# A change to a kernel

A Trainium2 kernel in Tile. Each change is traced through the code before it is run; then its result is given, and at the end why.

## The inputs

From the reference program:

~~~python
D_MODEL = 1024
BATCH = 1
SEQ = 2048
DEPTH = 1
DEC_BATCH = 1
DEC_SEQ = 64
PAST_LEN = 1024
CHUNK = 64
D_POOL = D_MODEL // 2
N_POOL_GROUPS = 4
POOL_GROUP = D_POOL // N_POOL_GROUPS
POOL_WINDOWS = (2, 4, 8, 16)
POOL_BUF = max(POOL_WINDOWS) - 1
D_LSTM = D_MODEL - D_POOL
N_HEADS = 4
HEAD_DIM = D_LSTM // N_HEADS
D_MIX = D_POOL + D_LSTM
D_IN = D_POOL + 4 * D_LSTM + 2 * N_HEADS
D_FF = 2816
CONV_W = 3
CONV_BUF = CONV_W - 1
EPS = 1e-6
kernel_name = 'hymba_pool_mlstm_convffn_stream'
_drawn_inputs = setup_inputs
def setup_inputs(seed: int = 0) -> dict:
    key = jax.random.key(seed)
    ks = jax.random.split(key, 32)
    f32 = jnp.float32
    nrm = lambda k, s, sc: jax.random.normal(k, s, f32) * sc
    b_i = nrm(ks[0], (DEPTH, N_HEADS), 0.1)
    b_f = jnp.linspace(3.0, 6.0, N_HEADS, dtype=f32)[None, :] + nrm(ks[1], (DEPTH, N_HEADS), 0.1)
    return {
        'x_prompt': nrm(ks[2], (BATCH, SEQ, D_MODEL), 1.0),
        'x_sample': nrm(ks[3], (DEC_BATCH, DEC_SEQ, D_MODEL), 1.0),
        'state_pool': nrm(ks[4], (DEPTH, DEC_BATCH, POOL_BUF, D_POOL), 1.0),
        'state_mlstm_C': nrm(ks[5], (DEPTH, DEC_BATCH, N_HEADS, HEAD_DIM, HEAD_DIM), 0.1),
        'state_mlstm_n': nrm(ks[6], (DEPTH, DEC_BATCH, N_HEADS, HEAD_DIM), 0.1),
        'state_mlstm_m': jax.random.uniform(ks[7], (DEPTH, DEC_BATCH, N_HEADS), f32, 0.0, 1.0),
        'state_conv': nrm(ks[8], (DEPTH, DEC_BATCH, CONV_BUF, 2 * D_FF), 1.0),
        'c_prompt': nrm(ks[9], (BATCH, D_MODEL), 1.0),
        'c_sample': nrm(ks[10], (DEC_BATCH, D_MODEL), 1.0),
        'w_ada': nrm(ks[11], (DEPTH, D_MODEL, 6 * D_MODEL), 0.5 * D_MODEL ** -0.5),
        'b_ada': nrm(ks[12], (DEPTH, 6 * D_MODEL), 0.01),
        'g_norm1': 1.0 + nrm(ks[13], (DEPTH, D_MODEL), 0.05),
        'w_in': nrm(ks[14], (DEPTH, D_MODEL, D_IN), D_MODEL ** -0.5),
        'b_gate': jnp.concatenate([b_i, b_f], -1),
        'w_pool': nrm(ks[15], (DEPTH, N_POOL_GROUPS, POOL_GROUP, POOL_GROUP), POOL_GROUP ** -0.5),
        's_pool': 1.0 + nrm(ks[16], (DEPTH, D_POOL), 0.05),
        'g_head': 1.0 + nrm(ks[17], (DEPTH, D_LSTM), 0.05),
        'w_out': nrm(ks[18], (DEPTH, D_MIX, D_MODEL), D_MIX ** -0.5),
        'g_norm2': 1.0 + nrm(ks[19], (DEPTH, D_MODEL), 0.05),
        'w_up': nrm(ks[20], (DEPTH, D_MODEL, 2 * D_FF), D_MODEL ** -0.5),
        'w_conv': nrm(ks[21], (DEPTH, CONV_W, 2 * D_FF), CONV_W ** -0.5),
        'b_conv': nrm(ks[22], (DEPTH, 2 * D_FF), 0.01),
        'w_down': nrm(ks[23], (DEPTH, D_FF, D_MODEL), D_FF ** -0.5),
        'g_final': 1.0 + nrm(ks[24], (D_MODEL,), 0.05),
    }
def setup_inputs(seed=0):
    import zlib
    import numpy as np
    out = dict(_drawn_inputs(seed))
    spreads = {}
    factors = {'state_pool': 3.271,
     'state_mlstm_m': 7.52,
     's_pool': 5.561,
     'g_head': 8.0,
     'b_conv': 34.177,
     'state_conv': 4.354}
    for name, (base, spread) in spreads.items():
        noise = np.random.default_rng([zlib.crc32(name.encode()), seed]).standard_normal(out[name].shape)
        drawn = base * np.exp(spread * noise) if base else spread * noise
        out[name] = __import__('jax').numpy.asarray(drawn.astype(out[name].dtype))
    for name, factor in factors.items():
        out[name] = (out[name] * factor).astype(out[name].dtype)
    return out
~~~

## The kernel

This version passes the check below. Parts that the changes do not touch are left out, as marked.

~~~python
from contextlib import ExitStack
import numpy as np
import concourse.bass as bass
import concourse.tile as tile
from concourse import mybir
from concourse._compat import with_exitstack
F32 = mybir.dt.float32
F32R = mybir.dt.float32r
AF = mybir.ActivationFunctionType
ALU = mybir.AluOpType
PSUM = bass.MemoryType.PSUM
DRAM = bass.MemoryType.DRAM
P = 128
D = 1024
KD = D // P
TP, TS = 2048, 64
NTOK = TP + TS
GT = 512
NG = TP // GT
TMAX = GT + TS
# ... lines 21 to 24 left out
NE = 3
# ... lines 26 to 30 left out
NH = 4
VC = (256, 264)
# ... lines 33 to 41 left out
BN = ("B11", "B21", "T2", "T3", "B22", "T1", "T4")
V_G1, V_G2, V_GF, V_SP, V_GH = 0, 8, 16, 24, 28
V_BC, V_WC, V_BA, V_CP, V_SC = 32, 76, 208, 256, 272
NV = 360
# ... lines 46 to 49 left out
def tile_layer(ctx: ExitStack, tc: tile.TileContext, xT, vecs, cst, rst, rowv, w_mod, w_ada, w_qkou, w_v, w_pool,
               w_out, w_up, w_down, st_C, st_pool, yT, o_pool, o_C, o_m, o_conv):
    nc = tc.nc
    act, dve, pool, pe = nc.scalar, nc.vector, nc.gpsimd, nc.tensor
    cp = ctx.enter_context(tc.tile_pool(name="cp", bufs=1))
    wp = ctx.enter_context(tc.tile_pool(name="wp", bufs=WB))
    pd = ctx.enter_context(tc.tile_pool(name="pd", bufs=1))
    large, small, third = [ctx.enter_context(tc.tile_pool(name=nm, bufs=b, space=PSUM))
                           for nm, b in (("pl", 4), ("ps", 2), ("pt", 2))]
    turn = {"mm": [large] * 4, "m2": [small, small, third, third]}
    def bank(nm, shape=(P, 512)):
        q = turn[nm]
        q.append(q.pop(0))
        return q[-1].tile(list(shape), F32, tag="bank", name=nm)
    dr = ctx.enter_context(tc.tile_pool(name="dr", bufs=1, space=DRAM))
    def mm_ps():
        return bank("mm")
    def m2_ps():
        return bank("m2")
    rctx, actx = ExitStack(), ExitStack()
    fctx = ctx.enter_context(ExitStack())
    sp = rctx.enter_context(tc.tile_pool(name="sp", bufs=5, side="right"))
    mx = rctx.enter_context(tc.tile_pool(name="mx", bufs=KD, side="right"))
    hp = actx.enter_context(tc.tile_pool(name="hp", bufs=KD))
# ... lines 74 to 80 stand in the diff
            try:
                next(q[0])
                return
# ... lines 84 to 90 stand in the diff
    UE = 16 + GT + 16 + TS
    def big(tile):
        return tile.bitcast(F32).rearrange("p a t -> p (a t)")
    def beside(pool_of, tag, k):
        t = pool_of.tile([P, 2 * TMAX], F32R, tag=tag, name=f"{tag}{k}")
        return t.rearrange("p (a t) -> p a t", a=2)
    def gap(pool_of, n):
        pool.memset(pool_of.tile([P, n], F32, tag=f"gap{n}", name=f"gap{n}", bufs=1), 0.0)
    gap(mx, SET)
# ... lines 100 to 102 left out
    V = cp.tile([P, NV], F32, tag="V", name="V")
    nc.sync.dma_start(out=V, in_=vecs)
# ... lines 105 to 121 left out
    GH = cp.tile([P, NH], F32, tag="GH", name="GH")
# ... lines 123 to 126 left out
    def raw_tile():
        return wp.tile([P, WN], F32, tag="raw", name="raw", bufs=RB)
# ... lines 129 to 134 left out
    def ada(m, first):
# ... lines 136 to 138 left out
        def load(i):
            if first:
                if i % 2 == 0 and i < len(todo):
                    w = a1.tile([P, 4, 256], F32, tag="w4", name="w4", bufs=5).rearrange("p (a b) c -> p a (b c)", a=2)
                    for d in range(2):
                        got[i + d] = w[:, d]
                        tc.keep_in_program_order(nc.sync.dma_start(out=w[:, d], in_=src[i + d]))
            elif i < len(todo):
                got[i] = raw_tile()[:, :512]
                nc.sync.dma_start(out=got[i], in_=src[i])
        lead = 4 if first else 3
        for i in range(lead):
            load(i)
        yield
        accs = []
        for i, (j, k) in enumerate(todo):
            if k == 0:
                acc = [a1.tile([P, 512], F32, tag="acc", name="acc", bufs=4) for _ in range(2)]
                accs += acc
            w = got.pop(i)
            for s in range(2):
                if k == 0:
                    dve.tensor_scalar(out=acc[s], in0=w, scalar1=CA[:, k, s:s + 1], scalar2=None, op0=ALU.mult)
                else:
                    dve.scalar_tensor_tensor(out=acc[s], in0=w, scalar=CA[:, k, s:s + 1], in1=acc[s],
                                             op0=ALU.mult, op1=ALU.add)
            load(i + lead)
            yield
        yield
        pt = m2_ps()
        for c, acc in enumerate(accs):
            pe.matmul(pt[32 * c:32 * c + 32, :], ones[:, 0:32], acc, start=True, stop=True)
        MR = scr()
# ... lines 172 to 174 left out
        pt = m2_ps()
        for n in range(4):
            pe.transpose(pt[:, n * P:(n + 1) * P], MR[:, n * P:(n + 1) * P], ident)
        for j in range(2):
            bia = V[:, V_BA + m * 8 + 4 * j:V_BA + m * 8 + 4 * j + 4]
# ... lines 180 to 185 left out
    def scale_cols(G, v0, m, k0, n):
        dve.scalar_tensor_tensor(out=G[:, k0:k0 + n], in0=MOD[:, m, k0:k0 + n], scalar=1.0,
                                 in1=V[:, v0 + k0:v0 + k0 + n].unsqueeze(2).broadcast_to([P, n, 2]),
                                 op0=ALU.add, op1=ALU.mult)
# ... lines 190 to 192 left out
    for g in range(NG):
# ... lines 194 to 197 left out
        o.blks = [(0, 256), (256, 576)] if o.last else [(0, GT)]
        o.segs = [(0, GT, 0)] + ([(GT, TMAX, 1)] if o.last else [])
        o.chunks = [(c * P, P, 0) for c in range(4)] + ([(GT, TS, 1)] if o.last else [])
        o.tsegs = [(0, 4, P, 0)] + ([(4, 5, TS, 1)] if o.last else [])
        o.pieces = []
        for bi, (lo, hi) in enumerate(o.blks):
            for (a, b, s) in o.segs:
                l, h = max(lo, a), min(hi, b)
                if l < h:
                    o.pieces.append((bi, l - lo, h - lo, l, h, s))
        groups.append(o)
# ... lines 209 to 214 stand in the diff
        out = []
        for c in (0, n // 2):
            w = n // 2
            new = (key, c) not in place_of
            kept = hl_kept[place_of.setdefault((key, c), len(place_of)), :, :, :w]
            out.append((src[:, c:c + w], w, OUT, kept) if new else (kept, w, WHOLE, None))
        return out
    for g in range(NG):
        rows = [[halves((hv, kh), w_v[hv][kh], 4 * VC[hv]) for kh in (0, 1)] for hv in (1, 0)]
        for kh in (0, 1):
            stream += [u for two in zip(rows[0][kh], rows[1][kh]) for u in two] if g == 0 else []
        stream += [u for hv in rows for kh in hv for u in kh] if g else []
        for hd in range(NH):
            for b in (4, 8, 12):
                stream += halves(b + hd, w_qkou[b + hd], 1024)
# ... lines 230 to 236 stand in the diff
    KEPT = (WS2, WS1)
    def down_order(nf):
        out = [(n, k) for n in range(NE - 1) for k in range(nf - 2)] + [(n, nf - 2) for n in range(NE - 1)]
        out += [(NE - 1, k) for k in range(nf - 1)] + [(n, nf - 1) for n in range(NE)]
        return out + [(n, k) for n in range(NE, KD) for k in range(nf)]
    def up_unit(f, i):
        return w_up[NF + f if i > 1 else f, :, (i % 2) * 512:(i % 2) * 512 + 512]
    wsplit = dr.tile([NF, len(KEPT), P, 2, 512], F32, tag="wsplit", name="wsplit")
    def sum_unit(g, f, i):
# ... lines 246 to 249 left out
    for g in range(NFG):
        for (f0, f1_) in PARTS:
            late = []
            for f in range(f0, f1_):
                stream += [(up_unit(f, 0), 512), (up_unit(f, 1), 512)] + late
                stream += [sum_unit(g, f, i) for i in (WS2, WS3, WS4, WS1)]
# ... lines 256 to 259 left out
            for i, (n, k) in enumerate(order):
                if i == f1_ - f0 - 2:
                    stream += late
                c = f0 + k // 4 * 4
                if k % 4 == 0 or (n, c) not in seen:
                    seen.add((n, c))
                    d = min(c + 4, f1_)
                    stream.append((w_down[n, :, c * P:d * P], (d - c) * P, OUT, None, ends and n >= NE))
# ... lines 268 to 270 left out
    class Unit:
        state = 0
        w = raw = None
        def home(self):
            if self.stays:
                return pair_of(spare[0].tile([P, XT], F32R, tag="hx", name="wt", bufs=2 * len(BN)), 512, 512)
            return wt_tile(self.n)
    def issue():
        u = Unit()
        src, u.n, place, u.keep, u.stays = stream[pos[0]] + (OUT, None, False)[len(stream[pos[0]]) - 2:]
        u.at = pos[0]
        if place == OUT:
            u.raw = raw_tile()
            nc.sync.dma_start(out=u.raw[:, :u.n], in_=src)
        else:
# ... lines 286 to 289 left out
            else:
                u.raw = u.w.bitcast(F32)[:, 1]
                nc.sync.dma_start(out=u.raw[:, :u.n], in_=src)
        pos[0] += 1
        pend.append(u)
    def work_out(u, upto=2):
        if u.state == 0 and upto > 0:
            if u.w is None:
                u.w = u.home()
            act.activation(u.w[:, 0, :u.n], u.raw[:, :u.n], AF.Copy)
            u.state = 1
        if u.state == 1 and upto > 1:
            dve.tensor_tensor(out=u.w[:, 1, :u.n], in0=u.raw[:, :u.n], in1=u.w[:, 0, :u.n].bitcast(F32), op=ALU.subtract)
# ... lines 303 to 306 left out
    def pump():
        while True:
            for i, u in enumerate(pend[:ahead[1]]):
                if u.w is not None or live[0] < ahead[2] or u.stays:
                    work_out(u, 2 if i < ahead[1] - ahead[3] else 1)
            if (pos[0] >= len(stream) or len(pend) >= ahead[0] or live[0] >= ahead[2]
# ... lines 313 to 316 left out
    def get_unit():
        if not pend:
            issue()
        u = pend.pop(0)
# ... lines 321 to 323 left out
    class Row:
        def __init__(self):
            self.units = []
        def at(self, i):
# ... lines 328 to 332 left out
    HIGHS = ((0, 0), (1, 0), (0, 1))
    quiet = []
    def gemm(ps, W, mv, o, ks=None, order=None, late=None, ups=(1, 3, 4, 6)):
        order = order or list(range(len(mv)))
        ks = ks or order
        for k in ks:
            if late is not None and k == late:
                drain(0, 2)
            at = order.index(k)
            U = W.at(at // 4)
            for pi, (a, b) in enumerate(PASSES):
                for bi, (lo, hi) in enumerate(o.blks):
                    pe.matmul(ps[bi][:, :hi - lo], U[:, a, k % 4 * P:(k % 4 + 1) * P], mv[k][:, b, lo:hi],
                              start=(at == 0 and pi == 0), stop=(k == order[-1] and pi == 2))
            if at in (1, 2, 4, 6, 7):
                tick(0)
            if at in ups and not quiet:
                tick(4)
            if at in (1, 3, 5) and o.last and not spare:
                tick(1)
            if at in ((2, 5) if o.g else (4,)) and not quiet and not spare:
# ... lines 354 to 359 stand in the diff
            if next(gen, 0) == 0:
                bg[2].remove(gen)
    def hl_tile(k):
        return beside(hp, "hl", k)
    def mx_tile(k):
        return beside(mx, "mx", k)
    def split(dst, src, w):
        act.activation(dst[:, 0, :w], src, AF.Copy)
        dve.tensor_tensor(out=dst[:, 1, :w], in0=src, in1=dst[:, 0, :w].bitcast(F32), op=ALU.subtract)
    def sq_acc(ssum, src, T, first):
        if first:
            act.activation(ssum[:, :T], src, AF.Square)
        else:
            s = scr()
            act.activation(s[:, :T], src, AF.Square)
            dve.tensor_tensor(out=ssum[:, :T], in0=ssum[:, :T], in1=s[:, :T], op=ALU.add)
    def ssum_tile():
        return sp.tile([P, TMAX], F32, tag="ssum", name="ssum", bufs=1)
    def rstd_cols(sums, o, out):
        ps = m2_ps()
        for ti, (lo, n, s) in enumerate(o.chunks):
            for i, t in enumerate(sums):
                pe.matmul(ps[:n, ti:ti + 1], t[:, lo:lo + n], ones[:, 0:1], start=(i == 0), stop=(i == len(sums) - 1))
        for (a, b, n, s) in o.tsegs:
            dve.tensor_scalar(out=out[:n, a:b], in0=ps[:n, a:b], scalar1=1.0 / D, scalar2=EPS,
                              op0=ALU.mult, op1=ALU.add)
            pool.tensor_tensor(out=out[:n, a:b], in0=out[:n, a:b], in1=half[:n, :b - a], op=ALU.pow)
    def col_sums(pt, src, o, first, last):
        for ti, (lo, n, s) in enumerate(o.chunks):
# ... lines 389 to 391 left out
    def rstd_rows(ssum, o, out, pt=None):
        R = scr() if pt is None else fscr()
        if pt is None:
            pt = m2_ps()
# ... lines 396 to 401 left out
        pt = m2_ps()
# ... lines 403 to 406 left out
        for (a, b, n, s) in o.tsegs:
            dve.tensor_scalar(out=out[:n, a:b], in0=pv[:n, a:b, 0], scalar1=1.0 / D, scalar2=EPS,
                              op0=ALU.mult, op1=ALU.add)
            pool.tensor_tensor(out=out[:n, a:b], in0=out[:n, a:b], in1=half[:n, :b - a], op=ALU.pow)
    def bcast(rs, o, box):
        rb = sp.tile([P, TMAX], F32, tag="rb", name="rb", bufs=1)
        dg = scr()
        dh = sp.tile([P, TMAX], F32R, tag="scr", name="dh")
        dl = sp.tile([P, TMAX], F32R, tag="scr", name="dl")
        for (a, b, n, s) in o.tsegs:
# ... lines 417 to 419 left out
            dve.tensor_tensor(out=v, in0=ident[:n, :n].unsqueeze(1).broadcast_to([n, b - a, n]),
                              in1=rs[:n, a:b].unsqueeze(2).broadcast_to([n, b - a, n]), op=ALU.mult)
            act.activation(dh[:n, lo:lo + w], dg[:n, lo:lo + w], AF.Copy)
            dve.tensor_tensor(out=dl[:n, lo:lo + w], in0=dg[:n, lo:lo + w], in1=dh[:n, lo:lo + w].bitcast(F32),
                              op=ALU.subtract)
        yield
        yield
        for (a, b, n, s) in o.tsegs:
            lo = a * P
            w = (b - a) * n
            ps = m2_ps()
            pe.matmul(ps[:, :w], ones_r[:n, :], dh[:n, lo:lo + w], start=True, stop=False)
            pe.matmul(ps[:, :w], ones_r[:n, :], dl[:n, lo:lo + w], start=False, stop=True)
            act.activation(rb[:, lo:lo + w], ps[:, :w], AF.Copy)
        box.append(rb)
        yield
    def modulate(dst, x, k, rb, G, sh, o):
        t = scr()
        for (a, b, s) in o.segs:
            dve.scalar_tensor_tensor(out=t[:, a:b], in0=x[:, a:b], scalar=G[:, k, s:s + 1], in1=rb[:, a:b],
                                     op0=ALU.mult, op1=ALU.mult)
            act.activation(dst[:, 0, a:b], t[:, a:b], AF.Identity, bias=sh(k, s))
            dve.scalar_tensor_tensor(out=dst[:, 1, a:b], in0=t[:, a:b], scalar=sh(k, s),
                                     in1=dst[:, 0, a:b].bitcast(F32), op0=ALU.add, op1=ALU.subtract)
    x2d = dr.tile([KD, P, NTOK], F32, tag="x2d", name="x2d")
    h2d = dr.tile([KD, P, FT], F32, tag="h2d", name="h2d")
    Bd = dr.tile([len(BN), 4, P, 2, FH], F32, tag="Bd", name="Bd")
# ... lines 447 to 450 left out
    def load_x(k, o):
        x = scr()
        nc.sync.dma_start(out=x[:, :o.T], in_=xT[k, :, o.t0:o.t0 + o.T])
        return x
    def norm_apply(o, box, h):
        xs = [big(hl_tile(k)) for k in range(KD)]
        for k, x in enumerate(xs):
            nc.sync.dma_start(out=x[:, :o.T], in_=xT[k, :, o.t0:o.t0 + o.T])
        yield
        for k, x in enumerate(xs):
# ... lines 461 to 474 left out
    def outproj(o, mix, between):
# ... lines 476 to 479 left out
        for rows in [(0, 1)] + [(n,) for n in range(2, KD)]:
            xs = nx
            Ws = [Row() for _ in rows]
            pss = [[mm_ps() for _ in o.blks] for _ in rows]
            if len(rows) == 1:
                gemm(pss[0], Ws[0], mix, o, order=order, ups=(4,))
            else:
                for W, ps in zip(Ws, pss):
                    gemm(ps, W, mix, o, ks=order[:6], order=order)
                quiet.clear()
                for W, ps in zip(Ws, pss):
                    gemm(ps, W, mix, o, ks=order[6:], order=order, late=1)
            while squares and squares[0][0] < rows[0] - (rows[0] < KD - 1):
                n, t = squares.pop(0)
                col_sums(pt, t, o, n == 0, False)
            nx = [load_x(rows[-1] + 1, o)] if rows[-1] + 1 < KD else []
            for n, x, ps in zip(rows, xs, pss):
                for (bi, pa, pb, a, b, s) in o.pieces:
                    dve.scalar_tensor_tensor(out=x[:, a:b], in0=ps[bi][:, pa:pb], scalar=gt1(n, s), in1=x[:, a:b],
                                             op0=ALU.mult, op1=ALU.add)
                nc.sync.dma_start(out=x2d[n, :, o.t0:o.t0 + o.T], in_=x[:, :o.T])
            if rows[0] == 0:
# ... lines 502 to 504 left out
            for n, x in zip(rows, xs):
                if o.last:
                    t = scr() if n < KD - 1 else fscr("ssum")
# ... lines 508 to 511 left out
        bg[0].append(stat2(o, ssum, squares, pt))
# ... lines 513 to 522 left out
    def fscr(dt=F32):
        if dt in ("rb", "rbn", "ssum"):
            return spare[0].tile([P, FT], F32, tag=dt, name=dt)
        return spare[0].tile([P, FT], dt, tag="fscr", name="fscr", bufs=6)
# ... lines 527 to 529 left out
    class Sums:
        def __init__(self):
            self.tiles = {}
        def make(self, nm, j):
            t = spare[0].tile([P, XT], F32R, tag="hx", name="hx", bufs=2 * len(BN))
            t = t.rearrange("p (r t) -> p r t", t=XR)
            if nm == NUDGED and j == 1:
                self.tiles[nm, j] = [t[:, 0:2, :FH], t[:, 2:3, :FH], t[:, 3:4, NUDGE:NUDGE + FH]]
            else:
                self.tiles[nm, j] = [t[:, 0:2, :FH], t[:, 2:4, :FH]]
            return self.tiles[nm, j]
        def load(self, nm):
            for j in range(2):
                t = self.make(nm, j)
                r = 0
                for v in t:
                    b, n = r % 2, v.shape[1]
                    nc.sync.dma_start(out=v.bitcast(F32), in_=Bd[BN.index(nm), 2 * j + r // 2, :, b:b + n])
                    r += n
        def at(self, nm, kc, part):
# ... lines 550 to 553 left out
    def bcast_cols(rs, t0, w, box, scr, r0=0):
# ... lines 555 to 576 left out
        for lo in range(0, w, FH):
# ... lines 578 to 590 left out
    def norm_h(o, rows, scr):
        todo = [(t0, k) for t0 in (o.t0, o.t0 + FH) for k in range(KD)]
        xs = []
        def load(i):
            t0, k = todo[i]
            xs.append(rows[i % 10])
            nc.sync.dma_start(out=xs[i], in_=x2d[k, :, t0:t0 + FH])
# ... lines 598 to 608 left out
    def sums_of(xs, scr, put):
# ... lines 610 to 614 left out
        def parts(*ops):
# ... lines 616 to 618 left out
            for nm, src in ops:
                hi, lo, end = put(nm)
# ... lines 621 to 663 left out
    def norm_sums(o, B, scr):
        xs = {}
        def load(kc):
            xs[kc] = [scr(), scr()]
            for x, k in zip(xs[kc], (kc, kc + 4)):
                nc.sync.dma_start(out=x[:, :FT], in_=h2d[k])
        load(1)
        yield
        for kc in range(1, 4):
            if kc < 3:
                load(kc + 1)
            for i, _ in enumerate(sums_of(xs.pop(kc), scr, lambda nm: (B.at(nm, kc, 0), B.at(nm, kc, 1), lambda: None))):
                if kc > 1 and i % 2 == 1 and kc * 4 + i // 2 - 8 < len(BN):
                    nm = BN[kc * 4 + i // 2 - 8]
# ... lines 678 to 700 left out
    if True:
        a1 = actx.enter_context(tc.tile_pool(name="a1", bufs=1))
        a2 = actx.enter_context(tc.tile_pool(name="a2", bufs=2))
        C = a1.tile([P, NCST - P], F32, tag="C", name="C")
        RST = a1.tile([4, TMAX], F32, tag="RST", name="RST")
        def up_sums():
            def load(f, c):
                w = a1.tile([P, 4, 256], F32, tag="w4", name="w4", bufs=5)
                for i in range(2):
                    tc.keep_in_program_order(nc.sync.dma_start(out=w[:, 2 * i:2 * i + 2, :], in_=w_up[NF * i + f].rearrange(
                        "p (h c) -> p h c", h=2)[:, :, c:c + 256]))
                return w
# ... lines 713 to 748 left out
        def norm1(o, xs, box):
            ssum = ssum_tile()
            def load(k):
                if o.g == 1 and k < KD:
                    tc.keep_in_program_order(nc.sync.dma_start(out=xs[k], in_=xT[k, :, o.t0:o.t0 + o.T]))
# ... lines 754 to 918 left out
        WPO = a1.tile([P, 2, 512], F32R, tag="WPO", name="WPO")
# ... lines 920 to 934 left out
        def small_inputs(*pairs):
            for out, src in pairs:
                tc.keep_in_program_order(nc.sync.dma_start(out=out, in_=src))
# ... lines 938 to 974 left out
        def gate_rows(o, gt, cols):
# ... lines 976 to 1011 left out
            dve.tensor_tensor(out=cc[:4, :T], in0=ir[:4, :T], in1=b_[:4, :T], op=ALU.subtract)
            act.activation(R4[0:4, :T], cc[:4, :T], AF.Copy)
            r = ir
            for (a, b, n, s) in o.tsegs:
                lo, w, m0 = a * P, (b - a) * n, mo[s]
                dve.tensor_tensor(out=r[:4, lo:lo + w], in0=b_[:4, lo:lo + w], in1=M[:, m0:m0 + w], op=ALU.subtract)
                act.activation(R4[64:68, lo:lo + w], M[:, m0:m0 + w], AF.Copy, scale=-2.0)
# ... lines 1019 to 1025 left out
            act.activation(RHL[0:4, :T], r[:4, :T], AF.Copy)
            dve.tensor_tensor(out=RHL[32:36, :T], in0=r[:4, :T], in1=RHL[0:4, :T].bitcast(F32), op=ALU.subtract)
# ... lines 1028 to 1031 left out
            for (a, b, n, s) in o.tsegs:
                pt = m2_ps()
# ... lines 1034 to 1043 left out
            pb = m2_ps()
# ... lines 1045 to 1050 left out
        def evac(o, ps, dst, fn, **kw):
            for bi, (lo, hi) in enumerate(o.blks):
                act.activation(dst[:, lo:hi], ps[bi][:, :hi - lo], fn, **kw)
        def proj(o, h, ups=(1, 3, 4, 6)):
            W = Row()
            ps = [mm_ps() for _ in o.blks]
            gemm(ps, W, h, o, ups=ups)
            return ps
        def proj_qko(o, h):
            q = a2.tile([P, TMAX], F32, tag="q", name="q")
            evac(o, proj(o, h), q, AF.Copy)
            k = a2.tile([P, TMAX], F32, tag="k", name="k")
            evac(o, proj(o, h), k, AF.Copy, scale=HD ** -0.5)
            th = a2.tile([P, TMAX], F32, tag="th", name="th", bufs=1)
            evac(o, proj(o, h, (1, 3, 4, 6, 7)), th, AF.Tanh, scale=0.5)
            return q, k, th
        def lstm(o, hd, qko, va, cols, mix):
# ... lines 1068 to 1070 left out
            at = a2.tile([P, TMAX], F32, tag="at", name="at")
            kw = a2.tile([P, 5, P], F32, tag="kw", name="kw", bufs=1)
            nd = a2.tile([P, 5, 129], F32, tag="nd", name="nd")
            for (a, b, n, s) in o.tsegs:
                lo, w = a * P, (b - a) * n
                pr = m2_ps()
                pe.matmul(pr[:n, :w], E_r[:, hd:hd + 1].broadcast_to([P, n]), RHL[:, lo:lo + w], start=True, stop=True)
                for ti in range(a, b):
                    c0 = (ti - a) * n
                    act.activation(at[:n, ti * P:ti * P + n], pr[:n, c0:c0 + n], AF.Exp, bias=CL[:n, ti, 0, hd:hd + 1])
                v = at[:n, lo:lo + w].rearrange("p (t c) -> p t c", c=n)
# ... lines 1082 to 1084 left out
            for (a, b, n, s) in o.tsegs:
                lo, w = a * P, (b - a) * n
                pk = m2_ps()
                for ti in range(a, b):
                    pe.transpose(pk[:n, (ti - a) * P:(ti - a + 1) * P], k[:, ti * P:ti * P + n], ident)
                dve.tensor_tensor(out=kw[:n, a:b, :], in0=pk[:n, :(b - a) * P].rearrange("p (t c) -> p t c", c=P),
                                  in1=CL[:n, a:b, 3, hd:hd + 1].broadcast_to([n, b - a, P]), op=ALU.mult)
            if o.last:
                yield
            for (a, b, n, s) in o.tsegs:
                lo, w = a * P, (b - a) * n
                pq = m2_ps()
# ... lines 1097 to 1100 left out
                dve.tensor_tensor(out=at[:n, lo:lo + w], in0=at[:n, lo:lo + w], in1=pq[:n, :w], op=ALU.mult)
# ... lines 1102 to 1104 left out
            for (a, b) in ((0, 3), (3, len(o.chunks))):
# ... lines 1106 to 1109 left out
                for ti in range(a, b):
                    out = nx.get(ti)
                    if out is None:
                        out = st[ti + 1] = sm.tile([P, 129], F32, tag=f"st{ti}", name=f"st{ti}", bufs=1)
                    dve.scalar_tensor_tensor(out=out, in0=st[ti], scalar=GL[:, ti * 4 + hd:ti * 4 + hd + 1],
                                             in1=pv[:, ti - a, :], op0=ALU.mult, op1=ALU.add)
            yield
            sq = sm.tile([P, 5], F32, tag="sq", name="sq")
            for ti, (lo, n, s) in enumerate(o.chunks):
                pc = bank("m2", (P, 3, 129))
                pe.matmul(pc[:n, 1, :], q[:, lo:lo + n], st[ti], start=True, stop=True)
                pe.matmul(pc[:n, 0, :], at[:n, lo:lo + n], va[:n, ti, hd, :], start=True, stop=True)
                act.activation(nd[:n, ti, :], pc[:n, 0, :], AF.Copy)
                dve.scalar_tensor_tensor(out=nd[:n, ti, :], in0=pc[:n, 1, :], scalar=CL[:n, ti, 1, hd:hd + 1],
                                         in1=nd[:n, ti, :], op0=ALU.mult, op1=ALU.add)
                jk = sm.tile([P, P], F32, tag="jk", name="jk", bufs=1)
                act.activation(jk[:n, :], nd[:n, ti, 0:128], AF.Square, scale=HD ** -0.5,
# ... lines 1127 to 1130 left out
            for (a, b, n, s) in o.tsegs:
                den = nd[:n, a:b, 128]
                dve.tensor_tensor(out=sf[:n, a:b], in0=den, in1=den, op=ALU.mult)
                dve.tensor_tensor(out=sf[:n, a:b], in0=sf[:n, a:b], in1=CL[:n, a:b, 2, hd], op=ALU.max)
                dve.scalar_tensor_tensor(out=sf[:n, a:b], in0=sf[:n, a:b], scalar=EPS, in1=sq[:n, a:b],
                                         op0=ALU.mult, op1=ALU.add)
                pool.tensor_tensor(out=sf[:n, a:b], in0=sf[:n, a:b], in1=half[:n, :b - a], op=ALU.pow)
                hs = nd[:n, a:b, 0:128]
                dve.tensor_tensor(out=hs, in0=hs, in1=sf[:n, a:b].unsqueeze(2).broadcast_to([n, b - a, P]),
                                  op=ALU.mult)
# ... lines 1141 to 1143 left out
            hp = scr()
            for (a, b, n, s) in o.tsegs:
                lo, w = a * P, (b - a) * n
                ph = m2_ps()
# ... lines 1148 to 1150 left out
                act.activation(hp[:, lo:lo + w], ph[:, :w], AF.Copy, scale=GH[:, hd:hd + 1])
            dve.scalar_tensor_tensor(out=hp[:, :T], in0=th[:, :T], scalar=1.0, in1=hp[:, :T],
                                     op0=ALU.add, op1=ALU.mult)
            split(mix, hp[:, :T], T)
            yield
        def poolmix(o, gi, ps, mix):
            w = 2 << gi
            u = a1.tile([P, UE], F32, tag="u", name="u")
            s1 = a1.tile([P, UE], F32, tag="s1", name="s1")
            s2 = a1.tile([P, UE], F32, tag="s2", name="s2")
            E = UE if o.last else 16 + GT
            pool.tensor_copy(u[:, 0:16], UH[:, 0, gi, :])
            uo = (16, GT + 32)
            for (bi, pa, pb, a, b, s) in o.pieces:
                d0 = uo[s] + a - (GT if s else 0)
                act.activation(u[:, d0:d0 + b - a], ps[bi][:, pa:pb], AF.Copy)
            if o.last:
                pool.tensor_copy(u[:, 16 + GT:32 + GT], UH[:, 1, gi, :])
                pool.tensor_copy(PO[:, 0, gi, :], u[:, GT + 1:GT + 16])
                pool.tensor_copy(PO[:, 1, gi, :], u[:, UE - 15:UE])
            else:
                pool.tensor_copy(UH[:, 0, gi, :], u[:, GT:GT + 16])
            cur, sh, st = u, 1, 1
            bufs = [s1, s2]
            for i in range(gi + 1):
                nx = bufs[i % 2]
# ... lines 1177 to 1181 left out
            df = scr()
            for (a, b, s) in o.segs:
                d0 = uo[s]
                n = b - a
                if o.g == 0:
                    dve.tensor_tensor(out=df[:, 0:16], in0=cur[:, 16:32],
                                      in1=C[:, C_CNT + 16 * gi:C_CNT + 16 * gi + 16], op=ALU.mult)
                    dve.tensor_tensor(out=df[:, 0:16], in0=df[:, 0:16], in1=u[:, 16:32], op=ALU.subtract)
                    a, d0, n = 16, 32, n - 16
                dve.scalar_tensor_tensor(out=df[:, a:b], in0=cur[:, d0:d0 + n], scalar=1.0 / w, in1=u[:, d0:d0 + n],
# ... lines 1192 to 1207 stand in the diff
            drain(1, 2, 3, 4)
            nc.sync.dma_start(out=o_pool, in_=PO)
            nc.sync.dma_start(out=o_C[:, 0], in_=SP[0])
            nc.sync.dma_start(out=o_C[:, 1], in_=SN)
            nc.sync.dma_start(out=o_m[0], in_=M[:, GT:GT + 1])
            nc.sync.dma_start(out=o_m[1], in_=M[:, TMAX + 1:TMAX + 2])
            actx.close()
            spare.append(fctx.enter_context(tc.tile_pool(name="f1", bufs=1)))
            B.append(Sums())
            bg[1].append(norm_sums(fgroups[0], B[0], fscr))
        for o in groups:
            drain(1)
            if o.g == 1:
                bg[4].append(up_sums())
            if o.g > 0:
                bg[3].append(ada(2 + o.g, False))
                tick(3)
            if o.g == 0:
                with tc.manual_schedule(engines={ET.PE, ET.Activation, ET.DVE, ET.Pool}):
                    ps_v = first()
                    small_inputs((RST, rst), (C, cst[:, P:NCST]), (mask, cst[:, NCST:NCST + P]))
# ... lines 1229 to 1233 left out
            if o.g == 0:
                dve.tensor_copy(M[:, GT + 1:GT + 2], RV[:, 2:3])
                dve.tensor_scalar(out=GH, in0=V[:, V_GH:V_GH + NH], scalar1=0.5, scalar2=None, op0=ALU.mult)
                t = scr()
# ... lines 1238 to 1241 left out
            else:
                xs = rows_of(groups[o.g + 1])
            mix = [None] * NH + [mx_tile(NH + hd) for hd in range(NH)]
            box, hn = [], []
            for hd in range(NH):
                qko = proj_qko(o, h)
                if hd == 0:
                    drain(0)
                if hd == 0 and o.g == 0:
# ... lines 1251 to 1259 stand in the diff
                        bg[1].append(norm_h(fgroups[0], xs, lambda dt: sp.tile([P, TMAX], dt, tag="scr", name="scr")))
                    else:
                        bg[1].append(norm1(groups[o.g + 1], xs, box))
            if o.g > 0:
                drain(3)
            quiet.append(1)
            mix[:NH] = [mx_tile(gi) for gi in range(NH)]
            for gi in U_ORDER:
                ps = proj(o, h)
# ... lines 1269 to 1275 stand in the diff
            else:
                bg[1].append(norm_apply(groups[o.g + 1], box, hn))
                outproj(o, mix, nothing)
            h = hn
        drain(1, 2, 3, 4)
        rctx.close()
    f1 = spare[0]
    f2 = fctx.enter_context(tc.tile_pool(name="f2", bufs=1, side="right"))
    turn.update(mm=[third] * 2 + [large] * 4, m2=[small] * 2)
# ... lines 1285 to 1292 left out
    def do(n=1):
        for _ in range(n):
            if todo:
                todo.pop(0)()
    def both_of(a, b):
        return lambda: (a(), b())
    def ext_tile(o, f, tag):
        ext = f1.tile([P, EX], F32, tag="e" + tag, name="e" + tag, bufs=EB)
        pool.tensor_copy(ext[:, 0:2], UC[:, f, :])
        if o.last:
            pool.tensor_copy(ext[:, PT + 2:PT + 4], V[:, V_SC + 2 * f:V_SC + 2 * f + 2])
        return ext
    def wc(j, f):
        return V[:, V_WC + 44 * j + f:V_WC + 44 * j + f + 1]
    def conv_scale(o, f, ext, tag):
# ... lines 1308 to 1314 left out
        act.activation(t[:, :E], ext[:, 2:2 + E], AF.Identity, scale=wc(2, f), bias=V[:, V_BC + f:V_BC + f + 1])
        return t
    def conv_tap(o, f, ext, t, j):
        E = EX - 2 if o.last else FT
        dve.scalar_tensor_tensor(out=t[:, :E], in0=ext[:, j:j + E], scalar=wc(j, f), in1=t[:, :E],
                                 op0=ALU.mult, op1=ALU.add)
    def spans(o, half):
        return [(pa, pb, a + 2 + 2 * s) for (i, pa, pb, a, b, s) in o.pieces if i == half]
    def product(ps, Bo, nm, first):
        pump()
        U = get_unit()
        for kc in range(4):
            for pi, (a, b) in enumerate(PASSES):
                pe.matmul(ps[:, :FH], U[:, a, kc * P:(kc + 1) * P], Bo.at(nm, kc, b),
                          start=(first and kc == 0 and pi == 0), stop=(kc == 3 and pi == 2), skip_group_check=not first)
            if kc % 2:
                tick(0)
# ... lines 1332 to 1335 left out
    def half_tile(nm):
        return f1.tile([P, FH], F32, tag=nm, name=nm)
    class Pair:
        def __init__(self, o, Bo, f, i, av):
            self.o, self.Bo, self.f, self.i, self.av = o, Bo, f, i, av
        def products(self, old):
# ... lines 1342 to 1352 left out
            self.s1 = half_tile("s1")
            act.activation(self.s1, b1[:, :FH], AF.Copy)
# ... lines 1355 to 1362 left out
            act.activation(self.u2, b1[:, :FH], AF.Copy)
            rest((old, Pair.scale_g))
            self.ea = ext_tile(o, f, "a")
            for (a, b, d) in spans(o, 0):
                dve.tensor_tensor(out=self.ea[:, d:d + b - a], in0=b2[:, a:b], in1=self.s1[:, a:b], op=ALU.add)
# ... lines 1368 to 1370 left out
            tick(1)
# ... lines 1372 to 1374 left out
        def copy_u4(self):
            self.u4 = half_tile("u4")
            act.activation(self.u4, self.b1[:, :FH], AF.Copy)
# ... lines 1378 to 1399 left out
        def gate(self):
            E = EX - 2 if self.o.last else FT
            dve.tensor_tensor(out=self.tg[:, :E], in0=self.ta[:, :E], in1=self.tg[:, :E], op=ALU.mult)
        def split_hi(self):
            t = f2.tile([P, XT], F32R, tag="av", name="av", bufs=6)
            self.apart = not (self.o.last and self.f >= PARTS[-1][0])
            if self.apart:
# ... lines 1407 to 1411 left out
                self.av[self.i] = lambda b, lo, hi: d[:, b, lo // FH, w * b * (lo // FH):w * b * (lo // FH) + hi - lo]
            else:
                d = pair_of(t, 2 * XR, FT)
                self.cuts = [(lambda b, lo=a, hi=e: d[:, b, lo:hi], a + 2 * s, e + 2 * s) for (a, e, s) in self.o.segs]
                self.av[self.i] = lambda b, lo, hi: d[:, b, lo:hi]
            for cut, a, b in self.cuts:
                act.activation(cut(0), self.of_tg(cut(0), a, b), AF.Copy)
# ... lines 1419 to 1421 left out
        def split_lo(self):
            for cut, a, b in self.cuts:
                dve.tensor_tensor(out=cut(1), in0=self.of_tg(cut(0), a, b), in1=cut(0).bitcast(F32), op=ALU.subtract)
    def reload(Bo):
        for nm in BN:
            Bo.load(nm)
            yield
            yield
    def load_x2(o, ks=range(KD)):
        x3 = []
        for k in ks:
            x = f2.tile([P, FT], F32, tag=f"x{k}", name=f"x{k}")
            got = nc.sync.dma_start(out=x, in_=x2d[k, :, o.t0:o.t0 + FT])
            if o.g > 0:
                tc.keep_in_program_order(got)
            x3.append(x)
        return x3
    def stat_cols(ps, out, tiles):
        nf = sum(1 for t in tiles if t == P)
        for (a, b, n) in ((0, nf, P), (nf, len(tiles), tiles[-1])):
            if a < b:
                dve.tensor_scalar(out=out[:n, a:b], in0=ps[:n, a:b], scalar1=1.0 / D, scalar2=EPS,
                                  op0=ALU.mult, op1=ALU.add)
                pool.tensor_tensor(out=out[:n, a:b], in0=out[:n, a:b], in1=half[:n, :b - a], op=ALU.pow)
    def final(o, x3, ssum):
        for _ in range(4):
            yield
        ps = m2_ps()
        tiles = [(t, min(P, FT - t)) for t in range(0, FT, P)]
        for ti, (t, n) in enumerate(tiles):
# ... lines 1452 to 1459 left out
        for k in range(KD):
            for a, b in ((0, FH), (FH, FT)):
                dve.scalar_tensor_tensor(out=x3[k][:, a:b], in0=x3[k][:, a:b], scalar=V[:, V_GF + k:V_GF + k + 1],
                                         in1=box[0][:, a:b], op0=ALU.mult, op1=ALU.mult)
# ... lines 1464 to 1467 left out
    def final_end(o, x3, sums, lo, hi):
        w = hi - lo
        tiles = [(t, min(P, hi - t)) for t in range(lo, hi, P)]
        for _ in range(4 if lo == 0 else 0):
            yield
        ps = m2_ps()
        rs = f1.tile([P, 5], F32, tag="rs", name="rs", bufs=2)
        for i, (sq, base) in enumerate(sums):
            for ti, (t, n) in enumerate(tiles):
# ... lines 1477 to 1481 left out
        pb = m2_ps()
        for ti, (t, n) in enumerate(tiles):
# ... lines 1484 to 1486 left out
        act.activation(rb[:, :w], pb[:, :w], AF.Copy)
        YG = ((0, 1), (1, 3), (3, 5), (5, 6), (6, 8))
        y = {}
        for (a, b) in YG:
            if a % 2 == 0 or b - a == 2:
                t = f1.tile([P, XT], F32R, tag="hx", name="y", bufs=2 * len(BN)).bitcast(F32)[:, :3 * w].rearrange(
# ... lines 1493 to 1497 left out
        def store(a, b):
            (nc.sync if a < 5 else nc.scalar).dma_start(
                out=yT[a:b, :, o.t0 + lo:o.t0 + hi].rearrange("k p t -> p k t"), in_=y[a][0][:, y[a][1]:y[a][1] + b - a, :w])
        if lo > 0:
            for k in (5, 6, 7):
                pool.tensor_tensor(out=y[k][0][:, y[k][1], :w], in0=x3[k][:, lo:hi], in1=rb[:, :w], op=ALU.mult)
        for (a, b) in YG:
            for k in range(a, b):
                if k < 5 or lo == 0:
                    dve.tensor_tensor(out=y[k][0][:, y[k][1], :w], in0=x3[k][:, lo:hi], in1=pb[:, :w], op=ALU.mult)
# ... lines 1508 to 1511 left out
    def fsq_acc(ssum, src, lo, hi, first):
        if first:
            act.activation(ssum[:, lo:hi], src, AF.Square)
        else:
            s = fscr()
            act.activation(s[:, lo:hi], src, AF.Square)
            pool.tensor_tensor(out=ssum[:, lo:hi], in0=ssum[:, lo:hi], in1=s[:, lo:hi], op=ALU.add)
# ... lines 1519 to 1521 left out
    for o in fgroups:
        Bo = B[o.g]
        for pi, (f0, f1_) in enumerate(PARTS):
            nf = f1_ - f0
            lastp = pi == len(PARTS) - 1
# ... lines 1527 to 1529 left out
            for f in range(f0, f1_):
                old, pair = pair, Pair(o, Bo, f, f - f0, av)
                if pi == 0 and not o.last and f == (1 if o.g else 0):
                    bg[1].append(prepare(fgroups[o.g + 1], next_scr if o.g else fscr))
                pair.products(old)
                if o.g == 0 and len(x3) < KD or pi == 0 and not bg[0]:
                    x3 += load_x2(o, range(len(x3), min(len(x3) + (3 if o.g else 2), KD)))
            if pi == 0:
                drain(0)
            if pi == 0 and o.g > 0:
                x3 += load_x2(o, range(len(x3), KD))
            if not o.last:
                if lastp:
                    drain(0, 1)
                    B.append(Sums())
                    bg[1].append(reload(B[-1]))
            if lastp:
                ssum = fscr("ssum")
            def down(ps, W, ks, secs, stays=False):
                for k in ks:
                    U = W.at(k // 4)
                    for (a, b) in PASSES:
                        for i, (lo, hi) in enumerate(secs):
                            pe.matmul(ps[i][:, :hi - lo], U[:, a, k % 4 * P:(k % 4 + 1) * P], av[k](b, lo, hi),
# ... lines 1554 to 1559 left out
                    else:
                        tick(1 - k % 2)
            def down_end(n, ps, secs):
                for i, (lo, hi) in enumerate(secs):
                    for (a, b, s) in o.segs:
                        a, b = max(a, lo), min(b, hi)
                        if a < b:
                            dve.scalar_tensor_tensor(out=x3[n][:, a:b], in0=ps[i][:, a - lo:b - lo], scalar=gt2(n, s),
                                                     in1=x3[n][:, a:b], op0=ALU.mult, op1=ALU.add)
                if not lastp:
                    return
                lo, hi = secs[0][0], secs[-1][1]
                if ends and n == KD - 1:
                    sq7 = fscr()
                    act.activation(sq7[:, :hi - lo], x3[n][:, lo:hi], AF.Square)
                    sums.append((sq7, lo))
                else:
                    fsq_acc(ssum, x3[n][:, lo:hi], lo, hi, n == 0)
                if ends:
                    act.activation(x3[n][:, lo:hi], x3[n][:, lo:hi], AF.Copy, scale=V[:, V_GF + n:V_GF + n + 1])
# ... lines 1580 to 1601 left out
            rows = {n: Row() for n in range(NE, KD)}
            for secs in [(c,) for c in ENDS] if ends else (both,):
                sums = [(ssum, 0)]
                for n in range(NE, KD):
                    ps = [mm_ps() for _ in secs]
                    down(ps, rows[n], range(nf), secs, ends)
                    down_end(n, ps, secs)
                if ends:
                    bg[0].append(final_end(o, x3, sums, *secs[0]))
        if not o.last:
            drain(1)
            bg[0].append(final(o, x3, ssum))
            x3 = []
    drain()
    nc.sync.dma_start(out=o_conv, in_=OC)
def _constants():
# ... lines 1618 to 1627 left out
    for h in range(NH):
# ... lines 1629 to 1631 left out
def kernel(**inputs):
# ... lines 1633 to 1643 left out
    sc = i["state_conv"][0, 0].reshape(2, 44, P).transpose(2, 1, 0).reshape(P, 88)
    arrays = {
        "xT": np.concatenate([i["x_prompt"][0], i["x_sample"][0]], 0).T.reshape(KD, P, NTOK),
        "vecs": np.concatenate([
            col(i["g_norm1"][0]), col(i["g_norm2"][0]), col(i["g_final"]), col(i["s_pool"][0]), col(i["g_head"][0]),
            col(i["b_conv"][0]), col(i["w_conv"][0]), col(i["b_ada"][0]), col(i["c_prompt"][0]),
            col(i["c_sample"][0]), sc], 1),
        "cst": _constants(),
        "rst": np.tile((np.arange(TMAX) % P != 0).astype(np.float32), (4, 1)),
        "rowv": np.stack([i["b_gate"][0, :4], i["b_gate"][0, 4:], i["state_mlstm_m"][0, 0]], 1),
        "w_mod": i["w_ada"][0][:, :2048].reshape(KD, P, 2, 4, 256)[:, :, ::-1].transpose(3, 0, 1, 2, 4).reshape(
            4, KD, P, 512),
        "w_ada": i["w_ada"][0][:, 2048:].reshape(KD, P, 4, 1024).transpose(2, 0, 1, 3),
# ... lines 1657 to 1663 stand in the diff
        "st_C": np.concatenate([i["state_mlstm_C"][0, 0].transpose(2, 0, 1),
                                i["state_mlstm_n"][0, 0].T[:, :, None]], 2),
        "st_pool": np.pad(i["state_pool"][0, 0].T.reshape(4, P, 15).transpose(1, 0, 2), ((0, 0), (0, 0), (1, 0))),
    }
    arrays = {k: np.ascontiguousarray(v) for k, v in arrays.items()}
    outs = {"yT": (KD, P, NTOK), "o_pool": (P, 2, 4, 15), "o_C": (P, 2, NH, 129), "o_m": (2, NH, 1),
            "o_conv": (P, 2, 2 * NF, 2)}
    nc = _bacc.Bacc("TRN2", target_bir_lowering=False, num_devices=1, dynamic_dma_scratch_size=1024)
    a = {k: nc.dram_tensor(k, v.shape, mybir.dt.from_np(v.dtype), kind="ExternalInput").ap() for k, v in arrays.items()}
    w_v = (a.pop("w_v0"), a.pop("w_v1"))
# ... lines 1674 to 1678 left out
    res = [np.ascontiguousarray(y[:TP])[None], np.ascontiguousarray(y[TP:])[None]]
    for s in range(2):
        Cn = r["o_C"][:, s]
        res += [
# ... lines 1683 to 1688 left out
    return tuple(res)
~~~

## The check

Each version is built for the chip and then run in the instruction-level simulator with its race detector on. The run must end, and the outputs must be finite and agree with the reference within bounds. A version can fail by a data race, a semaphore race, a deadlock, NaN or inf, wrong values, a read of memory that it has not written, or a refusal by the build. The simulator fills memory that was never written with NaN and refuses most reads of bytes that still belong to an earlier tile. Tile gives a tile its slot at its first write; tiles of one tag take their slots in the order in which the code first writes them, while other ready work may be reordered; a deadlock over slots is found when the kernel is built.

## Change 1, to the kernel above

~~~diff
--- before.py
+++ after.py
@@ -74,7 +74,7 @@
     sm = actx.enter_context(tc.tile_pool(name="sm", bufs=2))
     def scr():
         return sp.tile([P, TMAX], F32, tag="scr", name="scr")
-    bg = ([], [], [], [], [])
+    bg = ([], [], [], [], [], [])
     def tick(i=0):
         q = bg[i]
         while q:
@@ -84,7 +84,7 @@
             except StopIteration:
                 q.pop(0)
     def drain(*which):
-        for i in which or (0, 1, 2, 3, 4):
+        for i in which or (0, 1, 2, 3, 4, 5):
             while bg[i]:
                 tick(i)
     live = [0]
@@ -209,6 +209,7 @@
     U_ORDER = (3, 2, 1, 0)
     OUT, INSIDE, WHOLE = range(3)
     stream = []
+    w_fold = dr.tile([KD, P, 512], F32, tag="w_fold", name="w_fold")
     hl_kept = dr.tile([40, P, 2, WN], F32, tag="hl_kept", name="hl_kept")
     place_of = {}
     def halves(key, src, n):
@@ -230,7 +231,7 @@
         for gi in U_ORDER:
             stream += halves(gi, w_qkou[gi], 1024)
         for n in range(KD):
-            stream += [(w_out[n][:, c:c + 512], 512) for c in (512, 0)]
+            stream += [(w_out[n][:, 512:], 512), (w_fold[n], 512)]
     n_att = len(stream)
     wsum = dr.tile([NF, P, 4, 512], F32, tag="wsum", name="wsum")
     WS2, WS4, WS3, WS1 = range(4)
@@ -354,6 +355,8 @@
                 tick(3)
             if spare and at in (1, 3, 4, 6):
                 tick(1)
+            if at in (2, 6):
+                tick(5)
         for i in (1, 3):
             tick(i)
         for gen in list(bg[2]):
@@ -1192,16 +1195,43 @@
                                          op0=ALU.mult, op1=ALU.subtract)
             split(mix, df[:, :o.T], o.T)
             yield
-            sc = V[:, V_SP + gi:V_SP + gi + 1]
-            for (lo, hi) in o.blks:
-                pp = m2_ps()
-                for (pi, (wi, di)) in enumerate(((0, 0), (1, 0), (0, 1))):
-                    pe.matmul(pp[:, :hi - lo], WPO[:, wi, gi * P:(gi + 1) * P], mix[:, di, lo:hi],
-                              start=(pi == 0), stop=(pi == 2))
-                act.activation(mix[:, 0, lo:hi], pp[:, :hi - lo], AF.Copy, scale=sc)
-                dve.scalar_tensor_tensor(out=mix[:, 1, lo:hi], in0=pp[:, :hi - lo], scalar=sc,
-                                         in1=mix[:, 0, lo:hi].bitcast(F32), op0=ALU.mult, op1=ALU.subtract)
-            yield
+        def fold():
+            t = scr()
+            small_inputs((t[:, :512], w_pool.rearrange("p g c -> p (g c)")))
+            rows = {}
+            def load(gi):
+                rows[gi] = a1.tile([P, 4, 256], F32, tag="w4", name="w4", bufs=5).rearrange("p a b -> p (a b)")
+                small_inputs((rows[gi].rearrange("p (n c) -> p n c", c=P),
+                              w_out[:, :, gi * P:(gi + 1) * P].rearrange("n p c -> p n c")))
+            load(0)
+            yield
+            for gi in range(NH):
+                c = slice(gi * P, (gi + 1) * P)
+                sc = V[:, V_SP + gi:V_SP + gi + 1]
+                act.activation(WPO[:, 0, c], t[:, c], AF.Copy, scale=sc)
+                dve.scalar_tensor_tensor(out=WPO[:, 1, c], in0=t[:, c], scalar=sc, in1=WPO[:, 0, c].bitcast(F32),
+                                         op0=ALU.mult, op1=ALU.subtract)
+            yield
+            for gi in range(NH):
+                raw, parts = rows.pop(gi), []
+                if gi + 1 < NH:
+                    load(gi + 1)
+                for h in range(2):
+                    w = a1.tile([P, 2, 512], F32R, tag="w4", name="w4", bufs=5)
+                    parts.append(w)
+                    split(w, raw[:, h * 512:(h + 1) * 512], 512)
+                    yield
+                for h, w in enumerate(parts):
+                    pp = m2_ps()
+                    for pi, (a, b) in enumerate(HIGHS):
+                        pe.matmul(pp, WPO[:, a, gi * P:(gi + 1) * P], w[:, b, :], start=(pi == 0), stop=(pi == 2))
+                    nm = ("s1", "s2")[h]
+                    res = a1.tile([P, UE], F32, tag=nm, name=nm)[:, :512]
+                    act.activation(res, pp, AF.Copy)
+                    tc.keep_in_program_order(nc.sync.dma_start(
+                        out=w_fold[4 * h:4 * h + 4, :, gi * P:(gi + 1) * P].rearrange("n p c -> p n c"),
+                        in_=res.rearrange("p (n c) -> p n c", c=P)))
+                yield
         def nothing():
             pass
         def leave():
@@ -1251,9 +1281,7 @@
                     bg[3].append(ada(2, True))
                 if hd == 2 and o.g == 0:
                     small_inputs((SS, st_C), (UH[:, 1], st_pool))
-                    t = scr()
-                    small_inputs((t[:, :512], w_pool.rearrange("p g c -> p (g c)")))
-                    split(WPO, t[:, :512], 512)
+                    bg[5].append(fold())
                 bg[0].append(lstm(o, hd, qko, va, cols, mix[4 + hd]))
                 if hd == 0:
                     if o.last:
@@ -1269,7 +1297,7 @@
                 pg = poolmix(o, gi, ps, mix[gi])
                 next(pg)
                 bg[2].append(pg)
-            drain(1, 3)
+            drain(1, 3, 5)
             if o.last:
                 bg[1].append(early_sums())
                 outproj(o, mix, leave)
@@ -1657,7 +1685,7 @@
         "w_qkou": blocks(np.concatenate([w_in[:, :1536], w_in[:, 2048:2560]], 1), KD),
         "w_v0": v_cols[0].reshape(2, 4, P, 256).transpose(0, 2, 1, 3).reshape(2, P, 1024),
         "w_v1": v_cols[1].reshape(2, 4, P, 264).transpose(0, 2, 1, 3).reshape(2, P, 1056),
-        "w_pool": i["w_pool"][0].transpose(1, 0, 2),
+        "w_pool": i["w_pool"][0].transpose(2, 0, 1),
         "w_out": blocks(i["w_out"][0], KD),
         "w_up": blocks(i["w_up"][0], KD),
         "w_down": blocks(i["w_down"][0], NF),
~~~

### Trace

1. The hunks in order.
 - `bg` gets a sixth queue, and `drain` with no argument includes it.
 - `w_fold` is a new DRAM tile [8, 128, 512] F32.
 - In `stream`, the second unit of each output-projection row becomes `(w_fold[n], 512)` in place of `w_out[n][:, 0:512]`.
 - `gemm` adds `tick(5)` at `at` 2 and 6.
 - `poolmix` loses its three matmuls, its rescale of `mix` and its last yield.
 - `fold()` is new. It uses one `scr`, tag `w4` (bufs 5), `WPO`, `m2` banks, tags `s1`/`s2` (bufs 1) and writes `w_fold`.
 - At `hd == 2`, group 0, `bg[5].append(fold())` replaces the load and split of `WPO`.
 - `drain(1, 3, 5)` stands before `outproj`.
 - The host passes `w_pool` as `transpose(2, 0, 1)`.

2. Algebra. Formerly pooled[c] = sc[c] · sum_p df[p] · w_pool[g][p, c], then multiplied by W_out row g·128+c. The folded row p is sum_c w_pool[g][p, c] · sc[c] · W_out[g·128+c, :]. TensorE gives lhsT.T @ rhs, so lhsT needs c on partitions and p on columns. `transpose(2, 0, 1)` gives [c, g, p], which is that. `sc = V[:, V_SP + gi:...]` is per partition c, also right. The moving operand is `w_out[:, :, gi * P:(gi + 1) * P].rearrange("n p c -> p n c")`, with c of the pool on partitions and 8·128 output columns. Half h covers n = 4h..4h+3, and the store goes to `w_fold[4 * h:4 * h + 4, :, gi * P:(gi + 1) * P]`. Reading `w_fold[n]` as [128, 512] puts k = 0..3 at `k % 4 * P`, as before. The values are correct once everything is stored.

3. Operand legality. `pp` is [128, 512] F32, one 2 KiB bank. `w[:, b, :]` and `WPO[:, a, ...]` are both F32R in SBUF, produced by ScalarE and VectorE. `HIGHS` covers high·high, low·high and high·low. ScalarE evacuates `pp`, and the DMA reads SBUF, not PSUM. The `w4` tile is 4·256·4 = 4096 bytes, and the [P, 2, 512] form is also 4096. `res` takes 512 of UE = 608 columns. No SBUF tag grows.

4. Does `w4` deadlock against `ada(2, True)`, which uses the same tag? Two item columns of 8 k-tiles give 16 items if `todo` covers the 1024 columns; its line is left out. In the gemms of the heads, group 0 ticks queue 3 at `at == 4` and once at the end of each gemm, so twice per gemm. If it is queued at `hd == 0`, the six gemms of heads 1 and 2 give 12 ticks: the first yield, then items 0..10. Item 10 calls `load(14)`, the last tile. Three ada tiles (items 11; 12, 13; 14, 15) are live when `fold` is queued.

5. Continuing through head 3. Gemm 1: `at` 2 loads raw0 (4 live), `at` 4 consumes item 11, the end consumes 12. Gemm 2: `at` 2 loads raw1 and writes part 0, giving two ada tiles + raw0 + raw1 + one part = 5. `at` 4 consumes item 13, and `at` 6 writes part 1: one ada tile + 4 = 5. Later trips peak at raw, next raw and two parts = 4. The fifth slot is reached but not exceeded, so no cycle shows here.

6. `s1` and `s2` have one slot each, shared with `poolmix`. `next(pg)` in the caller runs the window sums and stops at a yield; `df` and `split(mix, ...)` come at a later resume, so fold ticks can fall between. A following `res` waits for `cur`'s reads, and the next pool group waits for `res`'s DMA. This closes on the printed lines; the loop body at 1177–1181 is left out.

7. Removal in `poolmix`. The old generator needed one more resume to overwrite `mix`; now `mix` is final after `split(mix, ...)`. Later gemm ends resume it until `next(gen, 0)` returns 0 and it is removed. Nothing printed waits on the dropped block.

8. When is each part of `w_fold` written? `fold` is queued after head 2's `proj_qko`. Remaining before `outproj`: three gemms of head 3 and four of `U_ORDER`, at 2 ticks each = 14. Resumes: 1 queues the loads, 2 makes `WPO`, then three per gi. gi 0 stores at resume 5, gi 1 at 8, gi 2 at 11, gi 3 at 14. Resume 14 is `at == 6` of the last pool gemm. Only there are columns 384:512 of every `w_fold[n]` written; columns 256:384 come at resume 11, which is `at == 2` of the third pool gemm.

9. When is `w_fold` read? The reader is not `outproj` but `issue()`: `nc.sync.dma_start(out=u.raw[:, :u.n], in_=src)`, called by `pump` ahead of use. In group 0's stream, the units after the last pool projection's two are `w_out[0][:, 512:]`, `w_fold[0]`, `w_out[1][:, 512:]`, `w_fold[1]`. The last pool gemm takes its second unit at `at == 4`. Is `w_fold[0]` then already in `pend`? It stands second in the queue, so a depth of two suffices.

10. The numbers in `ahead` are left out. The printed shape of `pump` still bears on it: `pend[:ahead[1]]` is worked with `2 if i < ahead[1] - ahead[3] else 1`, a queue with a fully split part and a half split part, while `len(pend) >= ahead[0]` is a separate bound for loads. That is a multi-unit prefetch. `live[0] >= ahead[2]` can also stop it, and the end of that condition (313–316) is left out. No printed guard compares `pos[0]` with the state of `fold`.

11. Does `drain(1, 3, 5)` close it? It runs after the last `proj(o, h)` returned, when the prefetched DMA has already been traced. Tile orders accesses by program order, so a read traced before the store becomes write-after-read: the store waits for the load. The load fetches columns 384:512 (k = 3) of `w_fold[0]` before anyone has written them. A deeper queue also catches `w_fold[1]`, and possibly columns 256:384. `keep_in_program_order` on the stores does not move them earlier.

12. Could `hl_kept` show the pattern is harmless? Its stores come from group 0's units and its reads (`WHOLE`) from group 1, a whole group later. The `w_fold` gap is two units. Groups 1 to 3 read finished data.

13. Remaining items. `t = scr()` in `fold` lives from `at` 2 to `at` 6 of one gemm, among five slots, and closes. `WPO` is written at resume 2 and read from resume 5. PSUM banks from `m2_ps()` are released inside one resume.

14. Weighing. The algebra, slots and operands hold. The one serious fault is the prefetch of `w_fold[0]` ahead of gi 3's store. Given any prefetch of two units at the last pool gemm, it happens on every schedule, because it is fixed in trace order. The bytes are never-written DRAM, filled with NaN, so the forecast is a read of unwritten memory, with NaN in the projection as its symptom. The doubt left is the unseen depth and the rest of `pump`'s guard.

Verdict before the run: it reads memory that it has not written, or goes out of bounds (chance of passing: 24 in 100).

### Result

The version produced NaN or inf.

~~~text
NonfiniteError: w_fold_128 has 32768 nan elements, 50%
~~~

## Trying a fix

Steps 9 to 11 found it. `w_fold_128` is `w_fold`; 32768 elements are half of [128, 512], so gi 2 and gi 3 were unstored when `issue()` prefetched `w_fold[0]`. A repair must hold the stream's first fold unit until all stores are traced; `pump` decides that.

~~~diff
--- before.py
+++ after.py
@@ -211,4 +211,5 @@
     stream = []
     w_fold = dr.tile([KD, P, 512], F32, tag="w_fold", name="w_fold")
+    fold_at, folded = [], []
     hl_kept = dr.tile([40, P, 2, WN], F32, tag="hl_kept", name="hl_kept")
     place_of = {}
@@ -232,4 +233,5 @@
             stream += halves(gi, w_qkou[gi], 1024)
         for n in range(KD):
+            fold_at.append(len(stream) + 1)
             stream += [(w_out[n][:, 512:], 512), (w_fold[n], 512)]
     n_att = len(stream)
@@ -311,5 +313,5 @@
                 if u.w is not None or live[0] < ahead[2] or u.stays:
                     work_out(u, 2 if i < ahead[1] - ahead[3] else 1)
-            if (pos[0] >= len(stream) or len(pend) >= ahead[0] or live[0] >= ahead[2]
+            if (not folded and pos[0] >= fold_at[0] or pos[0] >= len(stream) or len(pend) >= ahead[0] or live[0] >= ahead[2]
                     or sum(u.w is None for u in pend) >= RB
                     or pos[0] < n_att and sum(u.w is not None for u in pend) >= WB - 2):
@@ -1232,4 +1234,6 @@
                         out=w_fold[4 * h:4 * h + 4, :, gi * P:(gi + 1) * P].rearrange("n p c -> p n c"),
                         in_=res.rearrange("p (n c) -> p n c", c=P)))
+                if gi == NH - 1:
+                    folded.append(gi)
                 yield
         def nothing():
~~~

The prefetch stops in front of `w_fold[0]` until gi 3's two stores are traced, at the latest in `drain(1, 3, 5)`, so the load becomes a read after write. The last pool gemm still finds its units, and `w_out[0][:, 512:]` stands before the stop. The risk is a second fault hidden by the NaN, in the rounding or the slots, or a left-out tail of the condition that does not end the loop. Passing is likely. Chance of passing: 83 in 100.

The patched version passed the check.

The run confirms the hold in `pump`; the patched version was not run on a chip. It cures the fault, and gives up the prefetch of `w_fold[0]` and all units behind it until gi 3 is stored. "A repair must hold" is too strong: storing earlier would do. `get_unit` calls `issue()` unguarded when `pend` is empty; on the printed lines it reaches `w_fold[0]` only after `drain(1, 3, 5)`.

## Why change 1 failed

The deciding rule comes from the code and the check's rules: a load traced before its store becomes the earlier access, and DRAM never written holds NaN. In the passing kernel the same prefetch read `w_out`, a kernel input complete at launch, so no depth of prefetch could come too early.

A chip would be harmed: group 0 would multiply by whatever DRAM held, by the code's order (not run).

The trace in hindsight. Steps 8 to 11 decided it. Recounted, 3 + 4 gemms at two ticks give 14, as stated. Step 14 is false in "with NaN in the projection as its symptom": the result names the `w_fold` tile itself. The result settles step 11's "possibly columns 256:384": they were missing too. It also gives a lower bound for the depth left open in step 10: the load was issued after resume 8 and before resume 11, ahead of the third pool gemm's `at` 2 tick, so more than two units ahead. Step 4 rested on a left-out line for the length of `todo`. The run of the patched version showed no second fault.

To carry over. When a streamed weight that was a kernel input becomes a DRAM tile computed inside the kernel, compare the trace position of its last store with where the prefetcher issues the load, not with where the matmul uses it. A drain placed just before the consumer can be too late.
